# A change to a kernel

A Trainium2 kernel in Tile. Each change is traced through the code before it is run; then its result is given, and at the end why.

## The inputs

From the reference program:

~~~python
D_MODEL = 1024
BATCH = 1
SEQ = 1024
DEPTH = 2
CTX_LEN = 256
GRID_W = 64
D_GROUP = D_MODEL // 4
HG_HEADS = 4
HG_DK = D_GROUP // HG_HEADS
HG_DV = D_GROUP // HG_HEADS
HG_CHUNK = 16
RET_HEADS = 4
RET_DK = D_GROUP // RET_HEADS
RET_DV = D_GROUP // RET_HEADS
RET_CHUNK = 64
ROPE_BASE = 10000.0
GDN_HEADS = 4
GDN_DK = D_GROUP // GDN_HEADS
GDN_DV = D_GROUP // GDN_HEADS
GDN_CHUNK = 64
CONV_K = 3
S5_GROUP = 16
S5_GROUPS = D_GROUP // S5_GROUP
S5_STATE = 64
D_FF = 4 * D_MODEL
N_MOD = 6
EPS = 1e-6
LB_FLOOR = 1e-30
IN_SIZES = (D_GROUP, D_GROUP, D_GROUP, 2 * D_GROUP,
            D_GROUP, D_GROUP, D_GROUP, D_GROUP,
            3 * D_GROUP, D_GROUP, 2 * GDN_HEADS, 2 * GDN_HEADS,
            D_GROUP)
D_IN = sum(IN_SIZES)
kernel_name = 'hybrid_parallel_heads_dit_block'
F32 = jnp.float32
_first_inputs = setup_inputs
_narrow_inputs = setup_inputs
~~~

The reference program's inputs, by name, type and shape:

~~~text
x: float32 [1, 1024, 1024]
c: float32 [1, 1024]
ctx: float32 [1, 256, 1024]
c_ctx: float32 [1024]
mod_w: float32 [2, 1024, 6144]
mod_b: float32 [2, 6144]
norm1_g: float32 [2, 1024]
norm2_g: float32 [2, 1024]
w_in: float32 [2, 1024, 3600]
hgrn_lb_logits: float32 [2, 2, 256]
hgrn_norm_g: float32 [2, 64]
ret_decay_logit: float32 [2, 2, 4]
gdn_conv_w: float32 [2, 3, 3, 768]
gdn_a_log: float32 [2, 2, 4]
gdn_dt_bias: float32 [2, 2, 4]
gdn_norm_g: float32 [2, 64]
s5_lam_re: float32 [2, 2, 16, 64]
s5_lam_im: float32 [2, 2, 16, 64]
s5_log_dt: float32 [2, 2, 16]
s5_b_re: float32 [2, 16, 64, 16]
s5_b_im: float32 [2, 16, 64, 16]
s5_c_re: float32 [2, 16, 16, 64]
s5_c_im: float32 [2, 16, 16, 64]
s5_d: float32 [2, 256]
s5_glu_w: float32 [2, 256, 256]
s5_glu_b: float32 [2, 256]
w_out: float32 [2, 1024, 1024]
mlp_w1: float32 [2, 1024, 4096]
mlp_w2: float32 [2, 4096, 1024]
final_norm_g: float32 [1024]
~~~

## The kernel

This version passes the check below. Parts that the changes do not touch are left out, as marked.

~~~python
import math
import numpy as np
import concourse.bass as bass
import concourse.tile as tile
from concourse import mybir
F32 = mybir.dt.float32
F32R = mybir.dt.float32r
AF = mybir.ActivationFunctionType
ALU = mybir.AluOpType
MULT, ADD, SUB = ALU.mult, ALU.add, ALU.subtract
L, D, T, TC, TL = 2, 1024, 1280, 256, 1024
EPS = 1e-6
def host_consts():
# ... lines 14 to 16 left out
    c['ident'] = np.eye(128, dtype=f)
# ... lines 18 to 46 left out
def mx(k, name):
    tag, bufs = k.mxt
    return k.psum.tile([128, 512], F32, name=name, tag=tag, bufs=bufs)
def mc(k, name):
    return k.psum.tile([128, 512], F32, name=name, tag='mc', bufs=k.nmc)
def sums(k, p, weight, x):
    for i in range(4):
        q = slice(32 * i, 32 * i + 32)
        m = k.nc.tensor.matmul(p[q], weight, x[:, i * 128:i * 128 + 128], start=True, stop=True, tile_position=(0, 32 * i))
    return m
def gnorm(k, l, o, gtile, seg, eps, gv, kt, eq=None):
    nc = k.nc
    t0 = seg * 256
    tp = k.tp
    gate = tp.tile([128, 2, 256], F32, name='gn_gate', tag='gn_gate', bufs=2)
    nc.sync.dma_start(gate, k.z[l][gtile:gtile + 2, :, t0:t0 + 256].rearrange('k p t -> p k t'))
    sq = tp.tile([128, 512], F32, name='gn_sq', tag='gn_sq', bufs=1)
    nc.scalar.activation(sq.rearrange('p (k t) -> p k t', k=2), o, AF.Square)
    p2 = mx(k, 'gn_ss')
    k.pace('gn', sums(k, p2[:, 0:128], k.c['heads'], sq))
    sm = tp.tile([128, 128], F32, name='gn_sm', tag='gn_sm', bufs=1)
    nc.scalar.activation(sm, p2[:, 0:128], AF.Copy)
    nc.tensor.transpose(p2[:, 128:256], sm, k.c['ident'])
    ss = p2[:, 128:256].rearrange('p (c m) -> p c m', m=32)[:, :, 0:2]
    ms = tp.tile([128, 8], F32, name='gn_ms', tag='gn_ms', bufs=2)
    mv = ms.rearrange('p (c y) -> p c y', y=2)
    if eq is None:
        nc.vector.tensor_scalar(mv, ss, 1.0 / 64, float(eps), op0=MULT, op1=ADD)
    else:
        nc.vector.scalar_tensor_tensor(mv, ss, 1.0 / 64, eq[:, seg], op0=MULT, op1=ADD)
    r = tp.tile([128, 8], F32, name='gn_r', tag='gn_r', bufs=2)
    nc.gpsimd.tensor_tensor(r, ms, k.mhalf[:, :8], op=ALU.pow)
    th = tp.tile([128, 2, 256], F32, name='gn_th', tag='gn_sq', bufs=1)
# ... lines 80 to 88 stand in the diff
            m = nc.tensor.matmul(p3[:, tl, pr * 128:pr * 128 + 128], k.c['sel8'][:, tl * 2 + pr], rt, start=True, stop=True)
    k.pace('gn', m)
    nc.vector.tensor_tensor(o, o, p3, op=MULT)
    nc.vector.scalar_tensor_tensor(o, o, 0.5 if gv is None else gv, gate, op0=MULT, op1=MULT)
    nc.sync.dma_start(k.a[l][kt:kt + 2, :, t0:t0 + 256].rearrange('k p t -> p k t'), o)
def piped(gens):
    live = []
    for g in gens:
        live = [g] + live
        live = [x for x in live if next(x, live) is not live]
        yield
    while live:
        live = [x for x in live if next(x, live) is not live]
        yield
def pipe(gens):
    for _ in piped(gens):
        pass
def bwd_next(c, nctx, n):
    if c < nctx:
        return c + 1 if c + 1 < nctx else None
    return c + 1 if c + 1 < n else 0
def bwd_order(nctx, n):
    return list(range(nctx - 1, -1, -1)) + list(range(n - 1, nctx - 1, -1))
Y2 = (slice(0, 64), slice(64, 128))
XY = ((0, 0), (1, 1), (0, 1), (1, 0))
def hgrn(k, l, need_ctx):
    nc = k.nc
    tp = k.tp
    SB = tp.tile([128, 10, 2, 64], F32, name='hg_S', tag='hg_S')
    CD = tp.tile([128, 2, 2, 10], F32, name='hg_cd', tag='hg_cd')
# ... lines 119 to 124 left out
    def products(key, query, other=0):
# ... lines 126 to 128 left out
        for y in range(2):
            nc.scalar.activation(z[Y2[y], y].rearrange('p (b two s) -> p b two s', two=two, s=s), query[Y2[y]], AF.Copy)
        ps = mx(k, 'hg_pa')
# ... lines 132 to 138 left out
    def stage1(sg):
# ... lines 140 to 154 left out
        if full:
# ... lines 156 to 166 left out
            A = tp.tile([128, 8, 2, 64], F32, name='hg_A', tag='hg_A', bufs=1)
# ... lines 168 to 171 left out
        for li, s in enumerate((1, 2, 4, 8, 16, 32, 64)):
            nb = 256 // s
            if full:
                kp = tp.tile([128, 512], F32, name='hg_kp', tag='hg_kp', bufs=2)
                nc.scalar.activation(kp.rearrange('p (b two s) -> p b two s', two=2, s=s), pick(KK, s, 0, 512, 0), AF.Copy)
# ... lines 177 to 179 left out
                else:
                    for x in range(2):
                        nc.scalar.activation(A[Y2[x], :, 1 - x], ps[Y2[x]], AF.Copy)
                        nc.vector.tensor_copy(A[Y2[x], :, x], AD[Y2[x]])
# ... lines 184 to 188 left out
            sh = [128, nb, s]
            nc.gpsimd.tensor_tensor(kv4[:, 0, :, 0, :], kv4[:, 0, :, 0, :], bc(tv[:, 0, :, 1:2], sh), op=MULT)
            nc.gpsimd.tensor_tensor(kv4[:, 1, :, 1, :], kv4[:, 1, :, 1, :], bc(tv[:, 1, :, 0:1], sh), op=MULT)
            if full:
                qv4 = Q.rearrange('p d (b two s) -> p d b two s', two=2, s=s)
                nc.vector.tensor_tensor(qv4[:, 0, :, 1, :], qv4[:, 0, :, 1, :], bc(tv[:, 0, :, 0:1], sh), op=MULT)
                nc.vector.tensor_tensor(qv4[:, 1, :, 0, :], qv4[:, 1, :, 0, :], bc(tv[:, 1, :, 1:2], sh), op=MULT)
# ... lines 196 to 199 left out
        for c in range(2):
            ps = mx(k, 'hg_pt')
            for h2 in range(2):
                for d in range(2):
                    m = nc.tensor.transpose(ps[:, (h2 * 2 + d) * 128:(h2 * 2 + d) * 128 + 128],
                                            KK[:, d, h2 * 256 + c * 128:h2 * 256 + c * 128 + 128], k.c['ident'])
            k.pace('ht', m)
            kt = tp.tile([128, 2, 2, 2, 64], F32, name='hg_kt', tag='hg_kt', bufs=2)
            nc.scalar.activation(kt.rearrange('p k d y e -> p (k d y e)'), ps, AF.Copy)
            kts.append(kt)
        yield
        ps = mx(k, 'hg_pk')
# ... lines 212 to 220 left out
        nc.scalar.activation(SB[:, sg * 2:sg * 2 + 2].rearrange('p c k v -> p (c k v)'), ps[:, 256:512], AF.Copy)
# ... lines 222 to 234 left out
        ps = mx(k, 'hg_po')
        for h2 in range(2):
            for c in range(2):
                a = h2 * 256 + c * 128
                first = sg + c == 0
                for y in range(2):
                    h = 2 * h2 + y
                    m = nc.tensor.matmul(ps[Y2[y], a:a + 128], V[:, c, h * 64:h * 64 + 64],
                                         A[:, (h2 * 2 + c) * 2 + y].rearrange('p x i -> p (x i)'), start=True, stop=first)
# ... lines 244 to 249 left out
        nc.scalar.activation(OQ[:, 0].rearrange('p k t -> p (k t)'), ps, AF.Copy)
# ... lines 251 to 258 left out
    def stage3(sg):
        O, Qb = OQs[sg][:, 0], OQs[sg][:, 1]
        ps = mx(k, 'hg_po').rearrange('p (k t) -> p k t', k=2)
# ... lines 262 to 280 left out
    yield from piped([stage3(sg) for sg in range(4, 0, -1)])
# ... lines 282 to 286 left out
def ret(k, l, need_ctx):
# ... lines 288 to 295 left out
        V = k.tp.tile([128, 2, 256], F32, name='rt_v', tag='rt_v', bufs=2)
        nc.sync.dma_start(V, k.zr[l][2 * sg:2 * sg + 2].rearrange('n p c -> p n c'))
        return V
    def rope(row, t0):
        x = k.tp.tile([128, 2, 256], F32, name='rt_x', tag='rt_x', bufs=3)
# ... lines 301 to 313 left out
    def stage1(sg):
# ... lines 315 to 319 left out
        ps = mx(k, 'rt_pt')
        for c in range(2):
            for tl in range(2):
                m = nc.tensor.transpose(ps[:, c * 256 + tl * 128:c * 256 + tl * 128 + 128],
                                        kr[:, tl, c * 128:c * 128 + 128], k.c['ident'])
        k.pace('rt', m)
        kt = k.tp.tile([128, 2, 2, 256], F32, name='rt_kt', tag='rt_kt', bufs=1)
        for d in range(2):
            nc.vector.tensor_tensor(kt[:, d].rearrange('p c (h e) -> p c h e', h=4),
                                    ps.rearrange('p (c h e) -> p c h e', c=2, h=4),
                                    bc(k.rkd[:, d, None, :, None], [128, 2, 4, 64]), op=MULT)
        yield
        ps = mx(k, 'rt_pk')
        pv = ps.rearrange('p (c k d v) -> p c k d v', c=2, k=2, d=2)
        for c in range(2):
            for d in range(2):
                for h in range(4):
                    m = nc.tensor.matmul(pv[64 * (h % 2):64 * (h % 2) + 64, c, h // 2, d],
                                         kt[:, d, c, h * 64:h * 64 + 64],
                                         V[:, c, h * 64:h * 64 + 64], start=True, stop=True)
        k.pace('rk', m)
        nc.scalar.activation(S[:, sg * 2:sg * 2 + 2].rearrange('p c k d v -> p (c k d v)'), ps, AF.Copy)
        for c in (2 * sg, 2 * sg + 1):
            chain(c, c - 1 if c else None, 0)
        if sg == 0:
            for c in (1, 0):
                chain(c, bwd_next(c, 2, 10), 1)
    def chain(c, p, d):
        if p is None:
            return
        for tl in range(2):
            nc.vector.scalar_tensor_tensor(S[:, c, tl, d], S[:, p, tl, d], k.rcd[:, l, d, tl:tl + 1],
                                           S[:, c, tl, d], op0=MULT, op1=ADD)
    def stage2(sg):
        V = values(sg)
        kr = k.tp.tile([128, 2, 256], F32, name='rt_kr', tag='rt_kr', bufs=2)
        nc.sync.dma_start(kr.rearrange('p k t -> p (k t)'), k.kr[l][sg])
        q = rope(8, sg * 256)
        QD = k.tp.tile([128, 2, 2, 256], F32, name='rt_qd', tag='rt_qd', bufs=1)
        A = k.tp.tile([128, 2, 2, 2, 128], F32, name='rt_A', tag='rt_A', bufs=1)
        yield
        for y in range(2):
            nc.scalar.activation(QZ[Y2[y], y], q[Y2[y]].rearrange('p k t -> p (k t)'), AF.Copy)
        for d in range(2):
            nc.gpsimd.tensor_tensor(QD[:, d].rearrange('p k (c i) -> p k c i', c=2),
                                    q.rearrange('p k (c i) -> p k c i', c=2),
                                    bc(k.rqd[:, d, :, None, :], [128, 2, 2, 128]), op=MULT)
        for c in range(2):
            pa = mx(k, 'rt_pa').rearrange('p (k y i) -> p k y i', k=2, y=2)
            for h2 in range(2):
                a = h2 * 256 + c * 128
                m = nc.tensor.matmul(pa[:, h2], kr[:, h2, c * 128:c * 128 + 128], QZ[:, :, a:a + 128], start=True, stop=True)
            k.pace('ra', m)
            nc.vector.tensor_tensor(A[:, c], pa, k.rdm, op=MULT)
        yield
        ps = mx(k, 'rt_po')
        for h2 in range(2):
            for c in range(2):
                cc = sg * 2 + c
                o = ps[:, h2 * 256 + c * 128:h2 * 256 + c * 128 + 128]
                prev = [(d, p) for d, p in ((0, cc - 1 if cc else None), (1, bwd_next(cc, 2, 10))) if p is not None]
                for y in range(2):
                    h = 2 * h2 + y
                    m = nc.tensor.matmul(o[Y2[y]], V[:, c, h * 64:h * 64 + 64], A[:, c, h2, y], start=True, stop=not prev)
                for d, p in prev:
                    for r in Y2:
                        m = nc.tensor.matmul(o[r], S[r, p, h2, d], QD[r, d, h2, c * 128:c * 128 + 128],
                                             start=False, stop=(d, p) == prev[-1])
        k.pace('ro', m)
        o = k.tp.tile([128, 2, 256], F32, name='rt_o', tag='rt_o', bufs=2)
        nc.scalar.activation(o.rearrange('p k t -> p (k t)'), ps, AF.Copy)
        yield from gnorm(k, l, o, 12, sg, 64 * EPS, None, 2)
    yield from piped([stage1(sg) for sg in range(NS)])
    for c in range(9, 1, -1):
        chain(c, bwd_next(c, 2, 10), 1)
    yield from piped([stage2(sg) for sg in range(0 if need_ctx else 1, NS)])
# ... lines 396 to 436 left out
def ret_tables(k, l):
    nc = k.nc
    c = {}
    for n in ('relp', 'relm', 'qidx', 'kidx'):
        a = k.I[n]
        c[n] = k.tp.tile(list(a.shape), F32, name='c_' + n, tag=dict(relp='rt_xs', relm='rt_x', qidx='rt_x').get(n, 'rp_' + n),
# ... lines 443 to 509 left out
def chunk_of(st, d):
    if d == 0:
        return st
    return 3 - st if st < 4 else 23 - st
def gdn_conv(k, l, need_ctx, kq, vp):
    nc = k.nc
    cv = lambda nm, i: (vp if i == 'v' else kq).tile([128, T], F32, name=nm, tag='gd_cv', bufs=k.nv[1] if i == 'v' else k.ncv)
    gs = lambda nm, sh: k.gs.tile(sh, F32, name=nm, tag=nm, bufs=1)
# ... lines 518 to 532 left out
    def conv(nm, tl):
# ... lines 534 to 538 left out
        nc.scalar.activation(y[:, t0:], x[:, t0:], AF.Copy, scale=w(1, 1))
# ... lines 540 to 562 left out
    def tokens(nm, tl, y):
        t = cv('gd_x', nm)
        for c0 in (0, 4, 8):
            n = min(4, 10 - c0) * 128
            pt = mx(k, 'gd_pt')
            for c in range(0, n, 128):
                nc.tensor.transpose(pt[:, c:c + 128], y[:, c0 * 128 + c:c0 * 128 + c + 128], k.c['ident'])
            nc.scalar.activation(t[:, c0 * 128:c0 * 128 + n], pt[:, :n], AF.Copy)
# ... lines 571 to 577 left out
    for tl in range(2):
        _, ky, sq = conv('k', tl)
        pk = mx(k, 'gd_ss')
# ... lines 581 to 589 left out
        pk = mx(k, 'gd_ss')
# ... lines 591 to 594 left out
        for c0 in range(0, 20, 4):
            ps = mx(k, 'gd_kk')
# ... lines 597 to 605 left out
            if na == 2:
                nc.scalar.activation(t[:, :, 1], v[:, :, 1], AF.Copy)
# ... lines 608 to 614 left out
def gdn_stats(k, l):
    nc = k.nc
    g = k.g
    gs = lambda nm, sh: k.gs.tile(sh, F32, name=nm, tag=nm, bufs=1)
    tmp = lambda nm, sh, tag=None: k.tp.tile(sh, F32, name=nm, tag=tag or nm, bufs=1)
# ... lines 620 to 660 left out
    pg = mx(k, 'gd_g')
# ... lines 662 to 673 left out
    pt = mx(k, 'gd_gt')
    nc.tensor.transpose(pt[:80, :128], Gc.rearrange('p d c h -> p (d c h)'), k.c['ident'])
    gt = tmp('gd_gt', [80, 128], 'gd_ab')
    nc.scalar.activation(gt, pt[:80, :128], AF.Copy)
# ... lines 678 to 685 left out
def gdn_main(k, l, need_ctx, fp):
    nc = k.nc
    g = k.g
    tile_ = lambda nm, sh, bufs: k.tp.tile(sh, F32, name=nm, tag=nm, bufs=bufs)
    ln = lambda nm: fp.tile([128, 32, 32], F32, name=nm, tag='gd_ln', bufs=k.nln)
    early = lambda nm, sh, bufs: fp.tile(sh, F32, name=nm, tag=nm, bufs=bufs)
# ... lines 692 to 694 left out
    sc = lambda a, st: bc(a[:, st].rearrange('p h d -> p (h d)')[:, :, None], [128, 4, 64])
    Sst = []
    def front(b0):
# ... lines 698 to 705 left out
        if full:
            A, QD = w['A'], w['QD'] = quad('gd_A', k.gA), quad('gd_QD', k.gQ)
            tiles += [(A, k.kk[l][:, :, 1]), (QD, k.kv[l][:, :, 3])]
# ... lines 709 to 718 left out
        for d in range(2):
            E = Es[d]
            ef = E.rearrange('p n h c -> p (n h c)')
            if full:
                ge = early('gd_ge', half, 1)
                nc.scalar.activation(ge.rearrange('p n h c -> p (n h c)'), ef, AF.Exp)
                nc.gpsimd.tensor_tensor(QD[:, d], QD[:, d], ge, op=MULT)
# ... lines 726 to 730 left out
            if full:
                nc.vector.tensor_tensor(A[:, d], A[:, d], bc(k.c['gmask'][:, d, None, None], half), op=MULT)
                nc.gpsimd.tensor_tensor(A[:, d], A[:, d], E, op=MULT)
# ... lines 734 to 745 left out
        for j in range(1, 31):
            sh = [nl, 31 - j, j]
            u = tmp[:nl, :(31 - j) * j].rearrange('p (r c) -> p r c', c=j)
            eng.tensor_tensor(u, bc(TL[:nl, j + 1:, j:j + 1], sh), bc(TL[:nl, j:j + 1, :j], sh), op=MULT)
# ... lines 750 to 767 left out
    def back(w):
        M, TT, XX = w['M'], w['TT'], w['XX']
        Yn = k.tp.tile([128, 2, BS, 2, 32], F32, name='gd_Yn', tag='gd_Yn', bufs=1)
        pY = mx(k, 'gd_py')
        v = pY.rearrange('p (d s h c) -> p d s h c', s=4, h=2, d=2)
        for s in range(BS):
            for h2 in range(2):
                for d in range(2):
                    for y in range(2):
                        lo, hi = slice(64 * y, 64 * y + 32), slice(64 * y + 32, 64 * y + 64)
                        rhs = TT[hi, 0, s, h2, 32:64] if d == 0 else XX[hi, s, h2]
                        nc.tensor.matmul(v[lo, d, s, h2], M[hi, d, s, h2, 0:32], rhs, start=True, stop=True)
        for y in range(2):
            lo = slice(64 * y, 64 * y + 32)
            nc.scalar.activation(Yn[lo].rearrange('p d s h c -> p (d s h c)'), pY[lo], AF.Copy)
        pZ = mx(k, 'gd_pz')
        v = pZ.rearrange('p (d s h c) -> p d s h c', s=4, h=2, d=2)
        for s in range(BS):
            for h2 in range(2):
                for d in range(2):
                    for y in range(2):
                        lo, hi = slice(64 * y, 64 * y + 32), slice(64 * y + 32, 64 * y + 64)
# ... lines 790 to 792 left out
                        else:
                            nc.tensor.matmul(v[hi, d, s, h2], yn, TT[lo, 1, s, h2, 0:32], start=True, stop=True)
        for y in range(2):
            lo, hi = slice(64 * y, 64 * y + 32), slice(64 * y + 32, 64 * y + 64)
            nc.scalar.activation(TT[lo, 0, :, :, 32:64], v[lo, 0], AF.Copy)
            nc.scalar.activation(TT[hi, 1, :, :, 0:32], v[hi, 1], AF.Copy)
    def step(st, i, w):
        full = need_ctx or st >= 4
# ... lines 801 to 803 left out
        for d in range(2):
            nc.sync.dma_start(KV[:, d].rearrange('p a h c -> p (a h c)'),
                              k.kv[l][chunk_of(st, d), :, 0:3].rearrange('p a h c -> p (a h c)'))
        hv = lambda a: KV[:, :, a].rearrange('p d h c -> p h d c')
        s3 = lambda a: bc(a[:, st][:, :, :, None], [128, 2, 2, 64])
        S = Sst[-1] if st else None
        Vs = tile_('gd_Vs', [128, 2, 2, 64], k.nvs)
        nc.vector.tensor_tensor(Vs, hv(1), s3(s1), op=MULT)
        if st < 19:
            kd = tile_('gd_kd', [128, 2, 2, 64], 2)
            nc.gpsimd.tensor_tensor(kd, hv(0), s3(ekd), op=MULT)
        if st:
            p1 = mc(k, 'gd_p1')[:, 0:256].rearrange('p (h d c) -> p h d c', h=2, d=2)
# ... lines 817 to 822 left out
            for h2 in range(2):
                for d in range(2):
                    nc.vector.scalar_tensor_tensor(pre[:, h2, d], p1[:, h2, d], eg1[:, st, h2, d:d + 1], Vs[:, h2, d],
# ... lines 826 to 828 left out
        p2 = mc(k, 'gd_p2')
        u = p2[:, 0:256].rearrange('p (h d c) -> p h d c', h=2, d=2)
# ... lines 831 to 836 left out
        nc.vector.tensor_tensor(hd(Vn), hd(u), sc(s2, st), op=MULT)
        if st == 0:
            nc.vector.tensor_scalar(Vn.rearrange('p h d c -> p (h d c)'), Vn.rearrange('p h d c -> p (h d c)'), -1.0, None, op0=MULT)
        if st < 19:
            v3 = p2[:, 256:512].rearrange('p (h d c) -> p h d c', h=2, d=2)
# ... lines 842 to 847 left out
            if st:
                Sc = tile_('gd_Sc', [128, 2, 2, 64], 1)
                nc.gpsimd.tensor_tensor(hd(Sc), hd(S), sc(ctot, st), op=MULT)
# ... lines 851 to 853 left out
            Sst.append(Sn)
        if full:
            QD = w['QD']
            po = mc(k, 'gd_po')
            v = po[:, 0:256].rearrange('p (h d c) -> p h d c', h=2, d=2)
            for h2 in range(2):
                for d in range(2):
                    if st:
                        for r in Y2:
                            nc.tensor.matmul(v[r, h2, d], S[r, h2, d], QD[r, d, at[d], h2], start=True, stop=False)
                    for r in Y2:
                        m = nc.tensor.matmul(v[r, h2, d], Vn[r, h2, d], w['A'][r, d, at[d], h2], start=(st == 0), stop=True)
            k.pace('go', m)
            OE = tile_('gd_OE', [128, 2, 2, 64], 2)
            nc.scalar.activation(OE.rearrange('p h d c -> p (h d c)'), po[:, 0:256], AF.Copy)
            for d in range(2):
                c0 = chunk_of(st, d) * 64
                nc.sync.dma_start(k.og[l][d, :, :, c0:c0 + 64].rearrange('h p c -> p h c'), OE[:, :, d])
    n = 20 // BS
    fr = {0: front(0), 1: front(BS)}
    back(fr[0])
    for b in range(n):
        if b + 2 < n:
            fr[b + 2] = front((b + 2) * BS)
        for i in range(BS):
            if i == k.backat and b + 1 < n:
                back(fr[b + 1])
            with k.tc.high_priority(offset=k.chainprio):
                step(b * BS + i, i, fr[b])
            yield
# ... lines 884 to 890 stand in the diff
        yield from gnorm(k, l, o[0], 20, sg, None, k.gdg[:, l:l + 1], 4, eq=k.g['eq'])
    yield from piped([out(sg) for sg in range(0 if need_ctx else 1, 5)])
def host_params_s5(inp):
    o = {}
    g = lambda n: np.asarray(inp[n])
    dup = lambda a: np.concatenate([a, a], 0)
    gp = lambda a: dup(a.transpose(3, 0, 1, 2))
    dt = np.broadcast_to(g('s5_log_dt')[..., None], (2, 2, 16, 64))
    o['s5base'] = np.stack([gp(g('s5_lam_re')), gp(g('s5_lam_im')), gp(dt)], 1)
    b = [dup(g(n).transpose(2, 0, 1, 3)) for n in ('s5_b_re', 's5_b_im')]
    c = [dup(g(n).transpose(3, 0, 1, 2)) for n in ('s5_c_re', 's5_c_im')]
    o['s5bc'] = np.stack(b + c, 1)
    o['s5gb'] = g('s5_glu_b').reshape(2, 2, 128).transpose(2, 0, 1)
    d = np.zeros((2, 64, 2, 8), np.float32)
    d[:, :16] = g('s5_d').reshape(2, 8, 2, 16).transpose(2, 3, 0, 1)
    o['s5d'] = d.reshape(128, 2, 8)
    o['s5glu'] = g('s5_glu_w').reshape(2, 2, 128, 256).transpose(2, 0, 1, 3)
    return {k: np.ascontiguousarray(v) for k, v in o.items()}
def s5_params(k):
    nc = k.nc
    p = k.cpool
    V = nc.vector
    tt = lambda o, a, b, op: V.tensor_tensor(o, a, b, op=op)
    base = k.tp.tile([128, 3, 64], F32, name='sb_base', tag='sb_base', bufs=1)
    nc.sync.dma_start(base, k.I['s5base'].rearrange('p a l d g -> p a (l d g)'))
    lr, lim, ldt = (base[:, i] for i in range(3))
    n_ = [0]
    def tmp():
        n_[0] += 1
        return k.tp.tile([128, 64], F32, name=f'sb{n_[0]}', tag=f'sb{n_[0]}', bufs=1)
# ... lines 921 to 986 left out
    for n in (1, 2, 4):
        sh = [128, 64, n]
        ar, ai = bc(PR[:, :, n:n + 1], sh), bc(PI[:, :, n:n + 1], sh)
# ... lines 990 to 1024 left out
    k.s5 = dict(fr=fr, fi=fi)
    for n, t in (('r8', mag), ('uc', c), ('us', s)):
        o = k.s5[n] = p.tile([128, 32], F32, name='s5' + n)
# ... lines 1028 to 1033 left out
    k.s5.update(d=d, hb=hb)
# ... lines 1035 to 1040 left out
def s5_tables(k, l):
    nc = k.nc
    G, V = nc.gpsimd, nc.vector
    s = k.s5
    tile_ = lambda nm, sh, tag=None, bufs=1: k.tp.tile(sh, F32, name=nm, tag=tag or nm, bufs=bufs)
    for qi in range(4):
# ... lines 1047 to 1063 left out
        sh = [128, 4, 16]
        for d in range(2):
            f_r, f_i = bc(fr[:, d, :, None], sh), bc(fi[:, d, :, None], sh)
# ... lines 1067 to 1073 left out
        nc.scalar.activation(fl(B2[Y2[0]]), fl(BR[Y2[0]]), AF.Copy)
        nc.scalar.activation(fl(B2[Y2[1]]), fl(BI[Y2[1]]), AF.Copy, scale=-1.0)
        pts = []
        for d in range(2):
# ... lines 1078 to 1080 left out
            sh = [128, 4, 8, 16]
            V.tensor_tensor(ee, bc(pw(XP[:, 0]), sh), bc(BR[:, d, :, None, :], sh), op=MULT)
            G.tensor_tensor(et, bc(pw(XP[:, 1]), sh), bc(BI[:, d, :, None, :], sh), op=MULT)
            V.tensor_tensor(ee, ee, et, op=ADD)
            ps = mx(k, 's5_pe')
            for g in range(4):
                nc.tensor.transpose(ps[:, g * 128:g * 128 + 128], ee[:, g].rearrange('p s c -> p (s c)'), k.c['ident'])
            nc.scalar.activation(EIN[:, d].rearrange('p g c -> p (g c)'), ps, AF.Copy)
            pw = lambda a: (rev(a[:, d], 2) if d == 0 else a[:, d])[:, :, :, None]
            sh = [128, 4, 9, 16]
            ct = tile_('s5_ct', sh, 's5_et', 2)
            V.tensor_tensor(CA[:, d], bc(pw(XP[:, 0]), sh), bc(cr[:, :, None, :], sh), op=MULT)
            G.tensor_tensor(ct, bc(pw(XP[:, 1]), sh), bc(ci[:, :, None, :], sh), op=MULT)
            V.tensor_tensor(CA[:, d], CA[:, d], ct, op=ADD)
            ps = mx(k, 's5_pm')
# ... lines 1096 to 1104 left out
        for r in Y2:
# ... lines 1106 to 1108 left out
            nc.scalar.activation(MB[q, :, 0:128], f_, AF.Copy)
            nc.scalar.activation(MB[q, :, 128:240], b_[:, :, 16:128], AF.Copy)
# ... lines 1111 to 1130 left out
        while n < NB - 1:
            m = min(n, NB - 1 - n)
            sh = [128, 4, m]
            ar, ai = bc(f8(PC)[:, :, n:n + 1], sh), bc(f8(PS)[:, :, n:n + 1], sh)
# ... lines 1135 to 1145 left out
def s5(k, l, need_ctx):
    nc = k.nc
    tp = k.tp
    G, V = nc.gpsimd, nc.vector
    s = k.s5
    XG = tp.tile([128, 2, T], F32, name='s5_xg', tag='s5_xg')
    tile_ = lambda nm, sh, tag=None, bufs=1: tp.tile(sh, F32, name=nm, tag=tag or nm, bufs=bufs)
# ... lines 1153 to 1156 left out
    def blocks_of(tl):
        U = Us[tl] = tile_('s5_u', [128, 8, NB], bufs=2)
        for (t0, nn, n0) in ((0, 32, 0), (TC, 128, 32)):
            for g4 in range(2):
                raw, W = tile_('s5_in', [128, 8, 64], 's5_th', 3), tile_('s5_wi', [128, 4, 8, 16], 's5_wi', 1)
                c0 = tl * 128 + g4 * 64
                nc.sync.dma_start(raw[:nn], k.zs[l][t0:t0 + 8 * nn, c0:c0 + 64].rearrange('(n s) c -> n s c', s=8))
                nc.scalar.activation(W[:nn], raw[:nn].rearrange('n s (g c) -> n g s c', g=4), AF.Copy)
                ps = mx(k, 's5_pu')
                for g in range(4):
                    m = nc.tensor.transpose(ps[:, g * nn:g * nn + nn], W[:nn, g].rearrange('p s c -> p (s c)'),
                                            k.c['ident'][:nn, :nn])
                k.pace('su', m)
                nc.scalar.activation(U[:, g4 * 4:g4 * 4 + 4, n0:n0 + nn],
                                     ps[:, 0:4 * nn].rearrange('p (g n) -> p g n', g=4), AF.Copy)
    def quarter(qi):
# ... lines 1173 to 1184 left out
        for d in range(2):
            XX = [tile_('s5_x', [128, 2, NB], f's5_x{ri}') for ri in range(2)]
            pp = []
            for ri in range(2):
                ps = mx(k, 's5_px')
# ... lines 1190 to 1219 left out
            H = HS[d]
# ... lines 1221 to 1229 left out
        for g2 in range(2):
            ps = mx(k, 's5_py')
# ... lines 1232 to 1240 left out
            nc.scalar.activation(YYs[tl][:, g0:g0 + 2, lo:],
                                 ps[:, 0:2 * NB].rearrange('p (g n) -> p g n', g=2)[:, :, lo:], AF.Copy)
# ... lines 1243 to 1245 left out
    def finish(tl):
        YY = YYs[tl]
        for (t0, nn, n0) in segs:
            W = W_()
            for g4 in range(2):
                ps = mx(k, 's5_pw')
                for g in range(4):
                    m = nc.tensor.transpose(ps[:nn, g * 128:g * 128 + 128], YY[:, g4 * 4 + g, n0:n0 + nn], k.c['ident'])
                k.pace('sw', m)
                nc.scalar.activation(rev(W[:nn, :, g4 * 4:g4 * 4 + 4, :], 1).rearrange('p t g c -> p g t c'),
                                     ps[:nn].rearrange('p (g t c) -> p g t c', g=4, t=8), AF.Copy)
            for t4 in range(2):
                ps = mx(k, 's5_pu')
                for t in range(4):
                    m = nc.tensor.transpose(ps[:, t * nn:t * nn + nn], W[:nn, t4 * 4 + t].rearrange('p g c -> p (g c)'),
                                            k.c['ident'][:nn, :nn])
                k.pace('su', m)
                vw = lambda a: a[:, tl, t0:t0 + 8 * nn].rearrange('p (n t) -> p t n', t=8)[:, t4 * 4:t4 * 4 + 4]
                nc.scalar.activation(vw(XG), ps[:, 0:4 * nn].rearrange('p (t n) -> p t n', t=4), AF.Copy)
    blocks = ([(0, 256)] if need_ctx else []) + [(256, 512), (768, 512)]
    def gelu(tl):
        for (b0, bn) in blocks:
            x = XG[:, tl, b0:b0 + bn]
            a = tile_('s5_th', [128, 512], bufs=3)[:, :bn]
# ... lines 1270 to 1274 left out
    yield from piped([quarter(qi) for qi in range(4)])
    GW = tile_('s5_gw', [128, 2, 256], 's5_h', 2)
    nc.sync.dma_start(GW, k.I['s5glu'][:, l])
    for m in range(2):
        for (b0, bn) in blocks:
            ps = mx(k, 's5_pg')
            for kt in range(2):
                mm = nc.tensor.matmul(ps[:, :bn], GW[:, kt, m * 128:m * 128 + 128], XG[:, kt, b0:b0 + bn],
                                      start=(kt == 0), stop=(kt == 1))
            k.pace('sg', mm)
            th = tile_('s5_th', [128, 512], bufs=3)
# ... lines 1286 to 1314 left out
LAT = [(256, 512), (768, 512)]
ALL = [(0, 256)] + LAT
def split_st(k, st, shape):
    nc = k.nc
    hi = k.wp.tile(shape, F32R, name='w_hi', tag='w_hi', bufs=k.wb[1])
    lo = k.wp.tile(shape, F32R, name='w_lo', tag='w_lo', bufs=k.wb[1])
    fl = lambda a: a.rearrange({2: 'p a -> p a', 3: 'p a b -> p (a b)', 4: 'p a b c -> p (a b c)'}[len(shape)])
    nc.scalar.activation(fl(hi), fl(st), AF.Copy)
    k.wc += 1
    eng = nc.gpsimd if k.wc % k.wpool == 0 else nc.vector
    eng.tensor_tensor(fl(lo), fl(st), fl(hi).bitcast(F32), op=SUB)
    return hi, lo
def split_w(k, src, shape):
    st = k.wp.tile(shape, F32, name='w_st', tag='w_st', bufs=k.wb[0])
    k.nc.sync.dma_start(st, src)
    return split_st(k, st, shape)
# ... lines 1331 to 1336 left out
def mmt(k, name):
    k.mi += 1
    tag = k.mml[k.mi % len(k.mml)]
# ... lines 1340 to 1343 left out
def modulation(k, l, r, mp, wtag, tag='mo'):
    nc = k.nc
    MOD = k.mod[l]
    ps = k.psum.tile([128, 512], F32, name='mod_ps', tag=tag, bufs=k.nps[tag])
    q = wtag[2]
    for kt in range(8):
        for j in range(4):
            if j % q == 0:
                w = mp.tile([128, 512 * q], F32, name='w_mo', tag=wtag[0], bufs=wtag[1])
                nc.sync.dma_start(w, k.I['mod_w'][l, kt, :, r * 2048 + j * 512:r * 2048 + (j + q) * 512])
            nc.tensor.matmul(ps[32 * j:32 * j + 2], k.csil[:, kt], w[:, (j % q) * 512:(j % q) * 512 + 512],
                             start=(kt == 0), stop=(kt == 7), tile_position=(0, 32 * j))
            yield
    MR = k.sp.tile([128, 512], F32, name='mod_r', tag='pj_z', bufs=k.nz)
    nc.gpsimd.memset(MR, 0.0)
    for j in range(4):
        nc.vector.tensor_copy(MR[32 * j:32 * j + 2], ps[32 * j:32 * j + 2])
    pt = k.psum.tile([128, 512], F32, name='mod_pt', tag=tag, bufs=k.nps[tag])
    for q in range(4):
        nc.tensor.transpose(pt[:, q * 128:q * 128 + 128], MR[:, q * 128:q * 128 + 128], k.c['ident'])
    pv = pt.rearrange('p (q j s) -> p q j s', q=4, j=4)
    for s in range(2):
        o = MOD[:, s, r * 16:r * 16 + 16].rearrange('p (j q) -> p q j', j=4)
        b = k.vecs[:, l * 48 + r * 16:l * 48 + r * 16 + 16].rearrange('p (j q) -> p q j', j=4)
        nc.vector.tensor_tensor(o, pv[:, :, :, s], b, op=ADD)
    for i, nm in (((1, 96),), (), ((4, 112),))[r]:
        for s in range(2):
            a = MOD[:, s, i * 8:i * 8 + 8]
            g = k.vecs[:, nm + l * 8:nm + l * 8 + 8]
            nc.vector.scalar_tensor_tensor(a, a, 1.0, g, op0=ADD, op1=MULT)
def square(k, acc, x, kt, b0, bn):
# ... lines 1375 to 1379 left out
    sq = k.np_.tile([128, 512], F32, name='nr_sq', tag='t2', bufs=k.nt2)[:, :bn]
    nc.scalar.activation(sq, x, AF.Square)
    eng = nc.gpsimd if kt in k.sqp else nc.vector
    eng.tensor_tensor(a, a, sq, op=ADD)
def rnorm(k, acc, b0, bn):
# ... lines 1385 to 1394 left out
    for i in range(n):
        nc.tensor.transpose(rb[:, i * 128:i * 128 + 128], bc(r[:, i:i + 1], [128, 128]), k.c['ident'])
    return rb
def norm_mod(k, X, acc, l, part, b0, bn, H):
    nc = k.nc
    s = 1 if b0 == 0 else 0
    sl = slice(b0, b0 + bn)
    rb = rnorm(k, acc, b0, bn)
    for kt in range(8):
        hi, lo = H[kt]
        u = k.np_.tile([128, 512], F32, name='nm_u', tag='t2', bufs=k.nt2)[:, :bn]
        a = k.mod[l][:, s, (part + 1) * 8 + kt:(part + 1) * 8 + kt + 1]
        b = k.mod[l][:, s, part * 8 + kt:part * 8 + kt + 1]
        nc.vector.scalar_tensor_tensor(u, X(kt)[:, sl], a, rb[:, :bn], op0=MULT, op1=MULT)
        if kt in k.nlp:
            nc.scalar.activation(u, u, AF.Identity, bias=b)
            nc.scalar.activation(hi[:, sl], u, AF.Copy)
            nc.gpsimd.tensor_tensor(lo[:, sl], u, hi[:, sl].bitcast(F32), op=SUB)
        else:
            nc.scalar.activation(hi[:, sl], u, AF.Identity, bias=b)
            nc.vector.scalar_tensor_tensor(lo[:, sl], u, b, hi[:, sl].bitcast(F32), op0=ADD, op1=SUB)
def evict(k, out, ps):
# ... lines 1417 to 1419 left out
    else:
        k.nc.scalar.activation(out, ps, AF.Copy)
def proj_steps(k, l, H, rows, need_ctx):
# ... lines 1423 to 1430 left out
        ps = mmt(k, 'pj_ps')
# ... lines 1432 to 1452 left out
    if rows[0] == k.rowsA[0] and 'h' not in rows[:2]:
        W = [weights(r) for r in rows[:2]]
# ... lines 1455 to 1467 left out
    with k.tc.issue_after(m.ins), k.tc.high_priority(offset=-k.lowprio):
# ... lines 1469 to 1480 left out
def within(k, gen, tp, tag):
    while True:
        k.tp, k.mxt = tp, (tag, k.nps[tag])
        try:
            next(gen)
        except StopIteration:
            return
        yield
def weave(a, b, n):
    for _ in a:
        for _ in range(n):
            next(b, None)
    run(b)
def run(gen):
    for _ in gen:
        pass
def drain(k):
    run(k.filler)
def load_a(k, l, kts, pool, nt, blocks, pair):
    nc = k.nc
    A = {kt: pair() for kt in kts}
    few = len(kts) == 2
    for kt, (b0, bn) in [(kt, b) for b in blocks for kt in kts] if few or k.bm else [(kt, b) for kt in kts for b in blocks]:
        sc = 0.25 if kt >= 6 else 1.0
        if True:
            at = pool.tile([128, 512], F32, name='at', tag='t2', bufs=nt)
            sl = slice(b0, b0 + bn)
            nc.sync.dma_start(at[:, :bn], k.a[l][kt, :, sl])
            nc.scalar.activation(A[kt][0][:, sl], at[:, :bn], AF.Copy, scale=sc)
            nc.vector.scalar_tensor_tensor(A[kt][1][:, sl], at[:, :bn], sc, A[kt][0][:, sl].bitcast(F32),
                                           op0=MULT, op1=SUB)
    return A
def w_out(k, l, A, blocks, start, done, few=False):
    nc = k.nc
    kts = sorted(A)
    W = {}
    def weights(m):
        for c in [[i for i in kts if i // 4 == j] for j in sorted({i // 4 for i in kts})]:
            hi, lo = split_w(k, k.I['w_o'][l, m, :, c[0]:c[-1] + 1], [128, len(c), 128])
            W.update({(m, kt): (hi[:, j], lo[:, j]) for j, kt in enumerate(c)})
    def product(m, b0, bn):
        s = 1 if b0 == 0 else 0
        x = start(m, b0, bn)
        ps = mmt(k, 'wo_ps')
        sl = slice(b0, b0 + bn)
        yield from mm3(k, ps[:, :bn], [W[m, kt] + (A[kt][0][:, sl], A[kt][1][:, sl]) for kt in kts])
# ... lines 1527 to 1529 left out
    if few:
        a, n = kts[0], len(kts)
        for m in range(0, 8, 2):
            st = k.wp.tile([128, 2, n, 128], F32, name='w_st', tag='w_st', bufs=k.wb[0])
            for i in range(2):
                nc.sync.dma_start(st[:, i], k.I['w_o'][l, m + i, :, a:a + n])
            hi, lo = split_st(k, st, [128, 2, n, 128])
            W.update({(m + i, a + j): (hi[:, i, j], lo[:, i, j]) for i in range(2) for j in range(n)})
        for b0, bn in blocks:
# ... lines 1539 to 1541 left out
    for m in range(8):
        weights(m)
        for b0, bn in blocks:
            yield from product(m, b0, bn)
def mlp(k, l, H, X, blocks, final):
    nc = k.nc
    def up_w(f):
        W = [split_w(k, k.I['w_1'][l, f, :, 4 * i:4 * i + 4], [128, 4, 128]) for i in range(2)]
        return W, [k.xp.tile([128, T], F32R, name='hid', tag='hid', bufs=k.nhid) for _ in range(2)]
    def up(W, hid, b0, bn):
        hi, lo = hid
        sl = slice(b0, b0 + bn)
        ps = mmt(k, 'up_ps')
        run(mm3(k, ps[:, :bn], [(W[kt // 4][0][:, kt % 4], W[kt // 4][1][:, kt % 4], H[kt][0][:, sl], H[kt][1][:, sl])
                                for kt in range(8)]))
        r = k.xp.tile([128, 512], F32, name='up_r', tag='t2', bufs=k.nt2)
        q = k.xp.tile([128, 512], F32, name='up_q', tag='t2', bufs=k.nt2)
        nc.scalar.activation(r[:, :bn], ps[:, :bn], AF.Relu)
        nc.gpsimd.tensor_tensor(q[:, :bn], r[:, :bn], r[:, :bn], op=MULT)
        nc.scalar.activation(hi[:, sl], q[:, :bn], AF.Copy)
        nc.vector.tensor_tensor(lo[:, sl], q[:, :bn], hi[:, sl].bitcast(F32), op=SUB)
    def w2(f):
        return [split_w(k, k.I['w_2'][l, f, :, 512 * i:512 * i + 512], [128, 512]) for i in range(2)]
    def down(hs, ws, m, b0, bn):
        s = 1 if b0 == 0 else 0
        sl = slice(b0, b0 + bn)
        ps = mmt(k, 'dn_ps')
        c = slice((m % 4) * 128, (m % 4) * 128 + 128)
        run(mm3(k, ps[:, :bn], [(w[m // 4][0][:, c], w[m // 4][1][:, c], h[0][:, sl], h[1][:, sl])
                                for h, w in zip(hs, ws)]))
        g = k.mod[l][:, s, 40 + m:41 + m]
        nc.vector.scalar_tensor_tensor(X(m)[:, sl], ps[:, :bn], g, X(m)[:, sl], op0=MULT, op1=ADD)
    prev = None
    for f in range(0, 32, 2):
        if f == 0:
            us = [up_w(i) for i in range(2)]
            for b in blocks:
                for u in us:
                    up(*u, *b)
        else:
            us = []
            for i in range(2):
                us.append(up_w(f + i))
                for b in blocks:
                    up(*us[i], *b)
        hs = [u[1] for u in us]
        if prev is not None:
            ws = [w2(i) for i in (f - 2, f - 1)]
            for m in range(8):
                next(k.filler, None)
                for b in blocks:
# ... lines 1593 to 1596 left out
    for b in blocks:
# ... lines 1598 to 1601 left out
def program(k):
    from contextlib import ExitStack
    nc, tc = k.nc, k.tc
    with ExitStack() as es:
        pool = lambda st, name, **kw: st.enter_context(tc.tile_pool(name=name, bufs=1, **kw))
        near = lambda st, name, **kw: pool(st, name, reuse_waits='tile', **kw)
# ... lines 1608 to 1611 left out
        dt = lambda n, sh: {l: k.dp.tile(sh, F32, name=f'{n}{l}') for l in range(2)}
# ... lines 1613 to 1626 left out
        k.mml = DENSE
# ... lines 1628 to 1631 left out
        load_const(k, 'ident')
# ... lines 1633 to 1641 left out
        hs = ExitStack()
        k.wp = near(es, 'wp', side='right')
        with ExitStack() as st:
            k.np_ = pool(st, 'n0')
            xt = [k.np_.tile([128, T], F32, name=f'x0{i}') for i in range(8)]
            acc = k.np_.tile([128, T], F32, name='nr_acc')
            with ExitStack() as st2:
                k.tp = near(st2, 'su', side='right')
                gdn_params(k)
                s5_params(k)
            for b in ALL:
                if b == ALL[k.xat]:
                    run(modulation(k, 0, 0, k.np_, ('w_mo', 6, 2)))
# ... lines 1655 to 1657 left out
            k.hp = near(hs, 'hp', side='right')
            H = [hpair(k) for _ in range(8)]
            for b in ALL:
                norm_mod(k, lambda kt: xt[kt], acc, 0, 0, *b, H)
        for n in ('hmask', 'heads', 'gtri', 'gmask', 'sel8', 'dmask', 'lmask'):
            load_const(k, n)
        hi = lambda: tc.high_priority(offset=k.hiprio)
        for l in range(2):
            need = l == 0
            blocks = ALL if need else LAT
            xsrc = k.I['xT'] if l == 0 else xs
            k.mml = ('mm',)
            k.g = {}
            k.rows_done.clear()
            k.wpool, k.ecm = k.balance[0]
            k.filler = proj_steps(k, l, H, k.rowsA, need)
            drain(k)
            k.filler = proj_steps(k, l, H, k.rowsB, need)
            with ExitStack() as st:
                gv, gc, su, tb = (near(st, f'{n}{l}') for n in ('gv', 'gc', 'su', 'tb'))
                with hi():
                    for i, _ in enumerate(within(k, gdn_conv(k, l, need, gc, gv), su, 'mx')):
                        if i == k.statat:
                            gdn_stats(k, l)
                    if l == 0:
                        ret_params(k)
                        hg_params(k)
                    run(within(k, s5_tables(k, l), tb, 'mc'))
            with ExitStack() as st, hi():
                gs, fp = near(st, f'gs{l}'), near(st, f'gf{l}')
                run(within(k, gdn_main(k, l, need, fp), gs, 'mx'))
            drain(k)
# ... lines 1690 to 1710 stand in the diff
                        return x
                    run(w_out(k, l, A, blocks, start, lambda m, b0, bn, x: nc.sync.dma_start(xs[m, :, b0:b0 + bn], x)))
            k.hp = near(hs, f'hp{l}', side='right')
            k.mml = DENSE
            with ExitStack() as st:
                k.xp = k.np_ = near(st, f'ml{l}')
                t0 = blocks[0][0]
                Xt = [k.xp.tile([128, T], F32, name=f'x{i}') for i in range(8)]
# ... lines 1719 to 1725 stand in the diff
                new_acc = lambda: k.xp.tile([128, T], F32, name='nr_acc', tag='hid', bufs=k.nhid)
                acc = [new_acc()]
                H = [hpair(k) for _ in range(8)]
                def done(m, b0, bn, x):
                    square(k, acc[0], x, m, b0, bn)
                    if m == 7:
                        norm_mod(k, X, acc[0], l, 3, b0, bn, H)
                run(w_out(k, l, A, blocks, part, done, True))
                if l == 0 and k.nmod < 5:
                    k.mml = DENSE2
                    k.filler = (x for r in range(k.nmod - 2, 3) for x in modulation(k, 1, r, k.xp, ('w_mo', 2, 1)))
                H2 = [hpair(k) for _ in range(8)] if l == 0 else None
                def final(m, b0, bn):
                    k.mml = DENSE
                    if (m, b0) == (0, t0):
                        acc[0] = new_acc()
                    sl = slice(b0, b0 + bn)
                    if m is not None:
                        square(k, acc[0], Xt[m][:, sl], m, b0, bn)
                        return
                    if l == 0:
                        norm_mod(k, X, acc[0], 1, 0, b0, bn, H2)
                        return
                    rb = rnorm(k, acc[0], b0, bn)
                    for kt in range(8):
                        u = k.np_.tile([128, 512], F32, name='nm_u', tag='t2', bufs=k.nt2)
                        nc.vector.scalar_tensor_tensor(u, Xt[kt][:, sl], k.vecs[:, 128 + kt:129 + kt], rb,
                                                       op0=MULT, op1=MULT)
                        nc.sync.dma_start(k.O[kt, :, b0 - TC:b0 - TC + bn], u)
                mlp(k, l, H, X, blocks, final)
                if l == 0:
                    for kt in range(8):
                        nc.sync.dma_start(xs[kt], Xt[kt])
                H = H2
        hs.close()
DENSE = ('mm', 'mx', 'mc', 'mo', 'mm', 'mx', 'mc', 'mx')
DENSE2 = ('mm', 'mx', 'mc', 'mm', 'mx', 'mc', 'mx')
def tune(k):
    k.nps = dict(mm=2, mx=3, mc=2, mo=1)
    k.nmc = 2
    k.nmod = 3
    k.xat = 0
    k.bm = False
    k.gA, k.gM, k.gT, k.gQ = 3, 3, 2, 3
    k.nln, k.nvs = 3, 1
    k.psolve = ()
    k.hiprio = 6000
    k.convfirst = False
    k.cut = 8
    k.ratio = 3
    k.backat = 0
    k.rowsA = [16, 14, 17, 15, 18, 19, 'h']
    k.rowsB = ['r', 10, 11, 8, 9, 12, 13, 2, 3, 4, 5, 0, 1, 20, 21, 6, 7, 's']
    k.npace = {}
    k.lowprio = 8000
# ... lines 1781 to 1787 stand in the diff
    k.nhid = 6
    k.ncv, k.ntk, k.statat = 4, 1, 3
    k.nv = (2, 2)
def host_inputs(inputs):
    o = {}
    for f in (host_consts, host_consts_gdn):
        o.update(f())
    for f in (host_params, host_params_gdn, host_params_s5, host_dense):
        o.update(f(inputs))
    return o
def kernel(**inputs):
    import concourse.bacc as _bacc
    from concourse.bass_utils import run_bass_kernel_spmd as _run
    nc = _bacc.Bacc("TRN2", target_bir_lowering=False, num_devices=1)
    arrays, k = {}, K()
    k.I, k.c = {}, {}
    for name, a in host_inputs(inputs).items():
        arrays['in_' + name] = a
        k.I[name] = nc.dram_tensor('in_' + name, a.shape, F32, kind="ExternalInput").ap()
    k.O = nc.dram_tensor('out_0', (8, 128, TL), F32, kind="ExternalOutput").ap()
    with tile.TileContext(nc, schedule_with_timeline_sim=True) as tc:
        k.nc, k.tc = nc, tc
        tune(k)
        program(k)
    r = _run(nc, [arrays], core_ids=[0])
    out = np.asarray(r.results[0]['out_0'])
    return np.ascontiguousarray(out.reshape(D, TL).T)[None]
~~~

## The check

Each version is built for the chip and then run in the instruction-level simulator with its race detector on. The run must end, and the outputs must be finite and agree with the reference within bounds. A version can fail by a data race, a semaphore race, a deadlock, NaN or inf, wrong values, a read of memory that it has not written, or a refusal by the build. The simulator fills memory that was never written with NaN and refuses most reads of bytes that still belong to an earlier tile. Tile gives a tile its slot at its first write; tiles of one tag take their slots in the order in which the code first writes them, while other ready work may be reordered; a deadlock over slots is found when the kernel is built.

## Change 1, to the kernel above

~~~diff
--- before.py
+++ after.py
@@ -80,9 +80,10 @@
     nc.scalar.activation(th, gate, AF.Tanh, scale=0.5)
     nc.vector.scalar_tensor_tensor(gate, th, 1.0, gate, op0=ADD, op1=MULT)
     yield
-    nc.tensor.transpose(p2[:8, 256:384], r, k.c['ident'])
+    p4 = mx(k, 'gn_rt')
+    nc.tensor.transpose(p4[:8, :128], r, k.c['ident'])
     rt = tp.tile([8, 128], F32, name='gn_rt', tag='gn_rt', bufs=1)
-    nc.scalar.activation(rt, p2[:8, 256:384], AF.Copy)
+    nc.scalar.activation(rt, p4[:8, :128], AF.Copy)
     p3 = mx(k, 'gn_rb').rearrange('p (k t) -> p k t', k=2)
     for pr in range(2):
         for tl in range(2):
@@ -884,7 +885,7 @@
 def gdn_out(k, l, need_ctx):
     nc = k.nc
     def out(sg):
-        o = [k.tp.tile([128, 2, 256], F32, name='gd_o', tag='s5_th', bufs=3) for d in range(2)]
+        o = [k.tp.tile([128, 2, 256], F32, name='gd_o', tag='rt_x', bufs=3) for d in range(2)]
         for d in range(2):
             nc.sync.dma_start(o[d], k.og[l][d, :, :, sg * 256:sg * 256 + 256].rearrange('h p t -> p h t'))
         nc.vector.tensor_tensor(o[0], o[0], o[1], op=ADD)
@@ -1690,21 +1691,21 @@
             hs.close()
             hs = ExitStack()
             k.wpool, k.ecm = k.balance[1]
-            with ExitStack() as sr, hi():
-                with ExitStack() as sl:
-                    tp = near(sl, f's5{l}')
-                    with ExitStack() as sh:
-                        hg = within(k, hgrn(k, l, need), near(sh, f'hg{l}', side='right'), 'mx')
-                        if l == 0:
-                            for i, r in ((0, 1), (0, 2), (1, 0), (1, 1), (1, 2))[:k.nmod]:
-                                run(modulation(k, i, r, k.wp, ('w_st', k.wb[0], 1)))
-                        weave(within(k, gdn_out(k, l, need), tp, 'mc'), hg, 1)
-                        weave(within(k, s5(k, l, need), tp, 'mc'), hg, k.ratio)
-                    run(within(k, ret(k, l, need), near(sr, f'rt{l}', side='right'), 'mx'))
+            with ExitStack() as sl, ExitStack() as sr, hi():
+                with ExitStack() as st:
+                    rtp = near(st, f'rt{l}')
+                    hg = within(k, hgrn(k, l, need), near(st, f'hg{l}', side='right'), 'mx')
+                    if l == 0:
+                        for i, r in ((0, 1), (0, 2), (1, 0), (1, 1), (1, 2))[:k.nmod]:
+                            run(modulation(k, i, r, k.wp, ('w_st', k.wb[0], 1)))
+                    weave(within(k, gdn_out(k, l, need), rtp, 'mc'), hg, 1)
+                    weave(within(k, ret(k, l, need), rtp, 'mc'), hg, k.ratio)
+                run(within(k, s5(k, l, need), near(sl, f's5{l}'), 'mx'))
                 with ExitStack() as sa, tc.high_priority(offset=-k.hiprio):
-                    wa = near(sa, 'wa')
+                    wa = near(sa, 'wa', side='right')
+                    k.mml = ('mm', 'mo', 'mm')
                     pair = lambda: [wa.tile([128, T], F32R, name=n, tag='h', bufs=12) for n in ('ahi', 'alo')]
-                    A = load_a(k, l, (4, 5, 0, 1, 6, 7), wa, k.nwa, blocks, pair)
+                    A = load_a(k, l, (4, 5, 2, 3, 0, 1), wa, k.nwa, blocks, pair)
                     def start(m, b0, bn):
                         x = wa.tile([128, 512], F32, name='xp', tag='t2', bufs=k.nwa)[:, :bn]
                         nc.sync.dma_start(x, xsrc[m, :, b0:b0 + bn])
@@ -1719,7 +1720,7 @@
                 X = lambda kt: Xt[kt]
                 part = lambda m, b0, bn: Xt[m][:, b0:b0 + bn]
                 pair = lambda: [k.xp.tile([128, T], F32R, name=n, tag='hid', bufs=k.nhid) for n in ('ahi', 'alo')]
-                A = load_a(k, l, (2, 3), k.xp, k.nt2, blocks, pair)
+                A = load_a(k, l, (6, 7), k.xp, k.nt2, blocks, pair)
                 for b0, bn in blocks:
                     for kt in range(8):
                         nc.sync.dma_start(Xt[kt][:, b0:b0 + bn], xs[kt, :, b0:b0 + bn])
@@ -1781,7 +1782,7 @@
     k.chainprio = 2000
     k.wb = (3, 4)
     k.nt2 = 5
-    k.sqp, k.nva, k.nlp = (1, 4), (0, 2, 4, 6), (1, 3, 4, 5, 7); k.nlp = (2,4,6)
+    k.sqp, k.nva, k.nlp = (1, 4), (0, 2, 4, 6), (1, 3, 4, 5, 7)
     k.nz = 3
     k.nwa = 8
     k.balance = ((1, 4), (3, 4))
~~~

### Trace

1. The hunks, in order.
 - `gnorm`: the transpose of `r` moves from `p2[:8, 256:384]` to a new PSUM tile `p4 = mx(k, 'gn_rt')`, and `rt` is copied from it.
 - `gdn_out`: the tag of `o` goes from `s5_th` to `rt_x`, bufs 3, [128,2,256].
 - `program`: `ret` now runs in left pool `rtp` with `gdn_out`, beside `hgrn`, under PSUM tag `'mc'` (was `'mx'`). `s5` runs later, alone, under `'mx'` (was `'mc'`). `wa` moves to the right side, `k.mml` becomes `('mm','mo','mm')`, and the first `load_a` takes kts 4,5,2,3,0,1.
 - The later `load_a` takes (6, 7).
 - `tune`: the override `k.nlp = (2,4,6)` goes, leaving (1,3,4,5,7).

2. `gnorm`. `p2` is last read by the `mv` write, before the `yield`. `p4` is written after it on rows 0:8, columns 0:128, and the copy reads exactly that. `r` is [128,8] fp32 in SBUF, so the transpose gives [8,128]. The output is PSUM and the copy is on ScalarE, which the Trainium skill's PSUM page lets read PSUM. `p3` is first written from `rt`, so `p4` needs only older work and `p3` at most one more slot. This closes: no gnorm PSUM tile now lives across a yield.

3. `gdn_out` on `rt_x`. Per sg there are two tiles; `o[1]` is done at the add, while `o[0]` lives until the store. In trip 2, out(1) takes the third slot and the one `o[1]` of out(0) left; out(0) then finishes. The peak is three of three, and the release of out(0).o[0] needs only its own later gnorm half. `rope` uses the same tag, shape size and bufs 3. It closes.

4. Output projection order. `gnorm(..., 12, ..., 2)` of `ret` writes `k.a` rows 2:4 and `gdn_out` writes 4:6. `ret` has run before the first `load_a`. `sorted(A)` is 0..5, grouped as [0,1,2,3] and [4,5]; both slices `c[0]:c[-1]+1` are contiguous. The later call has a=6, n=2, slice 6:8. `sc = 0.25 if kt >= 6` goes by kt, so it follows rows 6 and 7. Every kt 0..7 is covered once. The `s5` store is in left-out lines.

5. `k.mml` with `'mo'`. PSUM totals mm 2 + mx 3 + mc 2 + mo 1 = 8 banks, unchanged. The modulations that use `'mo'` are run to the end by `run(...)` before this. The layer-1 filler has two modulations of 32 yields, fed by 15 trips of 8 `next` calls in `mlp` = 120. So no half-done `mo` tile remains. It closes.

6. Pools. On the left, `rtp` closes with `st` before `s5` opens. On the right, `hg` closes before `wa` opens, and `wa` closes with `sa`. Each side is last in, first out. `wa` holds 12 × 5120 + 8 × 2048 = 77,824 bytes; the `s5` and `hgrn` totals cannot be formed from the printed lines. This stays open.

7. `k.nlp`. Both branches of `norm_mod` give hi = rounded (u + b) and lo = (u + b) − hi. Only the engine choice changes.

8. `ret` under `'mc'`. `within` sets `k.mxt = (tag, k.nps[tag])`, so `mx` now gives `tag='mc', bufs=2`, where `'mx'` gave 3. Does some part of `ret` need three PSUM tiles at once? In stage1, `rt_pt` is drained by the `kt` writes before the yield, and `rt_pk` by the copy to `S`. One at a time suffices; `chain` uses SBUF only.

9. Stage2 by segments. Segment 0 loads V, kr and q. Segment 1 writes QZ, QD, then for c in 0,1 a tile `rt_pa` and `nc.vector.tensor_tensor(A[:, c], pa, k.rdm, op=MULT)`. Segment 2 writes `rt_po` from `A[:, c, h2, y]`, copies it to `o`, and starts gnorm. Segment 3 is the rest of gnorm.
 `A` has `tag='rt_A', bufs=1`, and `QD` has bufs 1.

10. `piped` by hand. `live = [g] + live` runs the newest first. Take layer 0, starting at sg 0:
 - Trip 1: sg 0, segment 0.
 - Trip 2: sg 1 segment 0; sg 0 segment 1. pa0(0) and pa1(0) are drained into A(0), which takes the only `rt_A` slot.
 - Trip 3: sg 2 segment 0; sg 1 segment 1; sg 0 segment 2.
 In trip 3 the `'mc'` tiles are first written in code order: pa0(1), pa1(1), po(0), gn_ss(0).

11. Slots in trip 3. pa0(1) is released only by its multiply into A(1). A(1)'s first write is that multiply, and needs the single `rt_A` slot, still held by A(0). A(0) is released after its readers, the matmuls `nc.tensor.matmul(o[Y2[y]], V[...], A[:, c, h2, y], ...)` into po(0). po(0) comes third in the `'mc'` order, behind pa1(1). pa0(1) and pa1(1) fill both slots, and pa1(1) too is drained only into A(1). So po(0) waits for pa0(1), pa0(1) for A(1), A(1) for A(0), and A(0) for po(0).

12. Can reordering break the cycle? Other ready work may move, but first writes within one tag keep code order, so po(0) cannot pass pa1(1). A(1) is one tile with both c halves, so it has one slot request. Stage2's earlier tiles on `'mc'` (stage1, gdn_out) are all drained and add nothing.

13. Does the same count explain the passing kernel? With three `'mx'` slots, pa0(1), pa1(1) and po(0) fit together; po(0) runs, A(0) is freed, and A(1) drains both pa tiles. In trip 4 the old `gn_ss` of sg 0 held one slot, but its release needed only its own transpose and copy, so po(1) got a slot afterwards. The count agrees with the passing code. The split to `p4` removes that hold but not the pa/A/po need of three.

14. `s5` on `'mx'` gets 3 slots instead of 2. `hgrn` keeps `'mx'`. The first `weave` runs `hgrn` to its end by `run(b)`, so the second only advances `ret`. Neither adds or removes a link of the cycle.

15. Weighing. The SBUF total of `s5` beside `wa`, or `rtp` beside `hg`, is unproved either way. The slot cycle in `ret` stage2 follows from printed lines on every schedule: `rt_A` bufs 1, two `rt_pa` before `rt_po`, two `'mc'` slots. The forecast is a deadlock over slots, found at build time in layer 0 when po(0) asks for its bank.

Verdict before the run: it deadlocks (chance of passing: 4 in 100).

### Result

The version deadlocked.

~~~text
DeadlockException: Deadlock detected!
Tile gn_gate_9773 (needed by I-9774, InstDMACopy from kernel.py::62) is waiting for a slot of tag 'gn_gate' (without tag= or offset=, a tile's tag is its name) of pool 'rt0' (bufs=2); all of that tag's slots are held by gn_gate_9609, gn_gate_9685.
Tile rt_v_9560 (needed by I-9561, InstDMACopy from kernel.py::298) is waiting for a slot of tag 'rt_v' (without tag= or offset=, a tile's tag is its name) of pool 'rt0' (bufs=2); all of that tag's slots are held by rt_v_9512, rt_v_9530.
Tile rt_x_9720 (needed by I-9723, InstDMACopy from kernel.py::305) is waiting for a slot of tag 'rt_x' (without tag= or offset=, a tile's tag is its name) of pool 'rt0' (bufs=3); all of that tag's slots are held by rt_x_9534, rt_x_9564, rt_x_9632.
Tile rt_qd_9546 (needed by I-9580, InstTensorTensor from kernel.py::365) is waiting for a slot of tag 'rt_qd' (without tag= or offset=, a tile's tag is its name) of pool 'rt0' (bufs=1); all of that tag's slots are held by rt_qd_9528.
Tile rt_A_9547 (needed by I-9585, InstTensorTensor from kernel.py::374) is waiting for a slot of tag 'rt_A' (without tag= or offset=, a tile's tag is its name) of pool 'rt0' (bufs=1); all of that tag's slots are held by rt_A_9529.
Tile rt_po_9590 (needed by I-9591, InstMatmult from kernel.py::384) is waiting for a slot of tag 'mc' of pool 'ps' (bufs=2); all of that tag's slots are held by rt_pa_9582, rt_pa_9586.
Tile rt_kr_9718 (needed by I-9719, InstDMACopy from kernel.py::357) is waiting for a slot of tag 'rt_kr' (without tag= or offset=, a tile's tag is its name) of pool 'rt0' (bufs=2); all of that tag's slots are held by rt_kr_9562, rt_kr_9630.
Tile w_st_10966 (needed by I-10967, InstDMACopy from kernel.py::1330) is waiting for a slot of tag 'w_st' (without tag= or offset=, a tile's tag is its name) of pool 'wp' (bufs=3); all of that tag's slots are held by w_st_10879, w_st_10885, w_st_10960.
[cut]
~~~

## Trying a fix

Steps 10 and 11 found it: rt_pa_9582 and rt_pa_9586 hold both mc slots, rt_po_9590 waits on them, and rt_A_9547 waits for rt_A_9529. Consuming each A before the next segment's rt_pa writes cures it without more SBUF and keeps ret on mc.

~~~diff
--- before.py
+++ after.py
@@ -373,5 +373,4 @@
             k.pace('ra', m)
             nc.vector.tensor_tensor(A[:, c], pa, k.rdm, op=MULT)
-        yield
         ps = mx(k, 'rt_po')
         for h2 in range(2):
~~~

Without that yield, po(n) is first written before pa0(n+1), so A(n) and QD(n) are released by older work and two mc slots suffice. The gnorm tiles gn_ss, p4 and p3 also need only earlier releases, and no buffer grows. Fewer segments are in flight for rt_v. The open risk is SBUF: the space of s5 beside wa rests on left-out lines, as does any fault the deadlock hid. Chance of passing: 80 in 100.

The patched version passed the check.

The pass confirms, for the check, that the slot cycle is gone and that no second fault was hidden behind it, `s5` beside `wa` included; the patched version was not run on a chip. The patch cures the fault and keeps `ret` on `'mc'`. It gives up one stage of the `stage2` pipeline, so the `rt_pa` work of one sg no longer stands ahead of the previous sg's `rt_po`. By the code a second `rt_A` slot would also break the cycle, at 4,096 more bytes per partition.

## Why change 1 failed

The check states the rule: a tile takes its slot at its first write, in code order within a tag. A tile may therefore wait only for slots that work not queued behind it can free. Before the change, `ret` used `'mx'` with 3 slots, so two `rt_pa` and one `rt_po` fitted at once, and the single `rt_A` slot was freed by an `rt_po` that already had its bank.

On a chip. The build stops while the instructions are being ordered, so no program exists and nothing reaches a chip.

The trace in hindsight. The forecast was right, and steps 10 and 11 decided it. The message confirms the slot waits; that the matmuls into `rt_po` are what frees `rt_A` is read from the code. By the code the last sentence of step 7 is too narrow: a `kt` in `k.nlp` also gets one more ScalarE instruction and has `u` rewritten in place, so more than the engine choice changes. The slot cycle does not rest on it. In step 8 "One at a time suffices" is false: in `stage1` the next sg's `rt_pt` is written ahead of the older sg's `rt_pk` and drains into `rt_kt`, `bufs=1`, whose slot only the matmuls into that `rt_pk` free. So `stage1` needs two slots, and `'mc'` has exactly two. Steps 4 and 6 rest in part on left-out lines, the `s5` store and the `s5` and `hgrn` tile sizes. The pass of the patched version settles the space doubt of step 6, and the row order, `'mo'` use and `k.nlp` of steps 4, 5 and 7, for the check. Step 14 also shows that the second `weave` receives an exhausted `hg`, so the value of `k.ratio` has no effect there.

To carry over. When a software-pipelined generator moves to a PSUM tag with fewer slots, list that tag's first writes for one middle trip in code order, newest stage first. Where the tiles ahead of an older stage's output can be drained only into an SBUF slot that this output frees (here `rt_A`, `bufs=1`), check that the tag has slots for all of them and one more for that output.
